# A change to a kernel

A Trainium2 kernel in raw Bass. Each change is traced through the code before it is run; then its result is given, and at the end why.

## The inputs

From the reference program:

~~~python
D_MODEL = 1024
BATCH = 1
SEQ = 512
DEPTH = 2
MEM_LEN = 256
Q_BLOCK = 128
MAX_GROUPS = 8
N_BRANCHES = 4
BRANCH_WIDTH = 256
MLA_HEADS = 4
MLA_NOPE = 64
MLA_ROPE = 32
MLA_V = 64
MLA_Q_RANK = 384
MLA_KV_RANK = 256
ROPE_THETA = 10000.0
SB_HEADS = 4
SB_HEAD_DIM = 64
FOX_HEADS = 4
FOX_HEAD_DIM = 64
MEM_HEADS = 4
MEM_HEAD_DIM = 64
MERGE_RANK = 128
RMS_EPS = 1e-6
LN_EPS = 1e-5
DEEPNORM_ALPHA = (2 * DEPTH) ** 0.25
DEEPNORM_BETA = (8 * DEPTH) ** -0.25
IN_SPLITS = (
    MLA_Q_RANK,
    MLA_KV_RANK,
    MLA_ROPE,
    3 * SB_HEADS * SB_HEAD_DIM,
    3 * FOX_HEADS * FOX_HEAD_DIM,
    FOX_HEADS,
    MEM_HEADS * MEM_HEAD_DIM,
    N_BRANCHES * BRANCH_WIDTH,
    MERGE_RANK,
)
IN_WIDTH = sum(IN_SPLITS)
HEAD_DIM = 64
GRID_W = 64
NQ_A = 4
NKV_A = 2
NQ_B = 4
NKV_B = 2
NH_C = 4
NQ_D = 4
NKV_D = 2
DIFF_DIM = HEAD_DIM // 2
BRANCH_W = 4 * HEAD_DIM
D_MIX = 4 * BRANCH_W
WINDOW = 128
NA_KH = 8
NA_KW = 16
EPS = 1e-6
NEG_INF = -1e30
_drawn_inputs = setup_inputs
def setup_inputs(seed=0):
    out = dict(first_inputs(seed))
    for name, value in second_inputs(seed + 1).items():
        if name != "x":
            out[name + "_2"] = value
    return out
def setup_inputs(seed=0):
    import zlib
    import numpy as np
    out = dict(_drawn_inputs(seed))
    spreads = {}
    factors = {'mem': 5.462,
     'mla_q_norm': 8.0,
     'mla_w_qb': 4.766,
     'mla_kv_norm': 8.0,
     'mla_w_kvb': 3.329,
     'fox_forget_bias': 3.524,
     'w_mem_kv': 5.187,
     'norm_g_2': 4.154,
     'qn_a_2': 8.0,
     'kn_a_2': 8.0,
     'sink_b_2': 8.0,
     'rpb_c_2': 8.0,
     'lam_q2_2': 4.734,
     'lam_k2_2': 8.0,
     'subln_d_2': 8.0,
     'final_g_2': 2.779}
    for name, (base, spread) in spreads.items():
        noise = np.random.default_rng([zlib.crc32(name.encode()), seed]).standard_normal(out[name].shape)
        drawn = base * np.exp(spread * noise) if base else spread * noise
        out[name] = __import__('jax').numpy.asarray(drawn.astype(out[name].dtype))
    for name, factor in factors.items():
        out[name] = (out[name] * factor).astype(out[name].dtype)
    return out
~~~

## The kernel

This version passes the check below. Parts that the changes do not touch are left out, as marked.

~~~python
import itertools
from contextlib import ExitStack
import numpy as np
import concourse.bass as bass
import concourse.mybir as mybir
F32 = mybir.dt.float32
F32R = mybir.dt.float32r
I32 = mybir.dt.int32
ALU = mybir.AluOpType
ACT = mybir.ActivationFunctionType
AXX = mybir.AxisListType.X
P = 128
S = 512
D = 1024
# ... lines 15 to 25 left out
    at = 0
    def put(name, a):
        nonlocal at
        a = np.asarray(a, np.float32)
        if a.shape[0] < P:
            a = np.concatenate([a, np.zeros((P - a.shape[0], a.shape[1]), np.float32)])
        CONST_COLS[name] = (at, at + a.shape[1])
        at += a.shape[1]
        parts.append(a)
# ... lines 35 to 91 left out
    def __init__(self, sem, step=1):
        self.sem, self.step, self.n, self.values = sem, step, 0, {}
    def mark(self, *keys, ends=()):
        self.n += self.step
        for k in keys:
            self.values[k] = self.n
        for use in ends:
            use.ended[self] = self.n
        return self.step
    def at(self, key):
        return self.values.get(key, 0)
class Counted:
    def then_inc(self, sem, n):
        return self
    def wait_ge(self, sem, n):
        return self
# ... lines 108 to 113 left out
class Waits:
    def __init__(self, e):
        self.e, self.seen = e, {}
    def wait_ge(self, signal, value):
        if self.seen.get(signal, 0) < value:
            self.seen[signal] = value
            self.e.wait_ge(signal.sem, value)
class Use:
    def __init__(self, slot, before):
        self.slot, self.before, self.ended = slot, before, {}
# ... lines 124 to 138 left out
def give(*uses):
    for u in uses:
        u.slot.busy, u.slot.since = False, next(GIVEN)
class Step:
    def __init__(self, kind, **at):
# ... lines 144 to 150 stand in the diff
        return 0, 2
    if br in ("mla", "sb", "fox"):
        return 0, i + 1
    if br == "B":
# ... lines 155 to 183 left out
def weights_in_order():
    out = []
    for l in range(2):
        for name, c0, n in (("mq", 2212, 256), ("g3", 3236, 256)):
            out.append((name, 8, n, l, c0))
# ... lines 189 to 193 left out
                                               ("fq", 1440), ("fk", 1696), ("fv", 1952))]
        out.append(("mr", 8, 128, l, 3492))
        out += [("mga", 9, 128, l, 128 * m) for m in range(8)]
# ... lines 197 to 203 stand in the diff
        out += [("wo2a", 6, 256, l, 256 * m) for m in range(4)]
        out.append(("wo2b", 2, D, l, 0))
    return out
WEIGHTS = weights_in_order()
# ... lines 208 to 210 left out
def plan(known):
    steps, measured, table = [], {}, [None]
    def put(kind, **at):
        sets = FUNCTIONS.get(kind)
        if sets and table[0] not in sets:
            table[0] = sets[0]
            steps.append(Step("set", name=sets[0]))
        if kind == "table" and at["n"] == 12:
            table[0] = LOGS
        steps.append(Step(kind, **at))
        return steps[-1]
    banks = [Slot(i) for i in range(8)]
    ALL, G, OB = Ring(banks), Ring(banks[0:3]), Ring(banks[7:8])
    GR, AT = [ALL], Ring(banks[3:7])
# ... lines 225 to 257 left out
    def wdone(j):
        last = next(s for s in reversed(steps) if s.kind == "mm" and s["j"] == j)
# ... lines 260 to 267 left out
    def gemm(mode, j, c0, c1, act, ks, n=S, tile=0, b=None, off=0, start=True):
        if b is None:
            b = GR[0].take()
        yield from pieces(ks, start=start, mode=mode, j=j, c0=c0, c1=c1, act=act, n=n, tile=tile, b=b, off=off)
        return b
    def drain(g):
        while True:
            try:
                next(g)
            except StopIteration as e:
                return e.value
    def run(g):
        last = None
        for x in g:
            if x is not None:
                last = x
        return last
    def features(ep, i, src=()):
# ... lines 286 to 308 left out
    def attention(l, br, front, finish):
# ... lines 310 to 346 left out
        before, late = None, None
# ... lines 348 to 373 left out
    def softmax_front(l, br, c, i, sm, rt):
# ... lines 375 to 396 left out
    def out_gated(u, yc):
        def f(l, br, c, ob):
            ta = TA.take()
            put("out", l=l, br=br, c=c, b=ob, ta=ta, u=u, yc=yc)
            give(ta)
        return [u], f
# ... lines 403 to 405 left out
    def rest_of(g):
        while step(g) is not None:
            pass
    def alongside(tag, main, fill, tail=iter(())):
        GR[0], AT.slots = (Ring(banks[0:2]), banks[2:7]) if tag[0] == "D" else (G, banks[3:7])
# ... lines 411 to 442 left out
    def finish_main(tail):
        rest_of(tail)
        GR[0] = ALL
# ... lines 446 to 639 left out
    for l in range(2):
# ... lines 641 to 648 left out
        box = {}
        tail = alongside(f"mem{l}", attention(l, "mem", softmax_front, out_gated(u, 6)), mla_proj(l, box))
        u_before, u, box = u, box["u"], {}
        def then(tail, *uses, f=None):
            yield from tail
            give(*uses)
            if f:
                f()
# ... lines 657 to 662 left out
        tail = then(tail, u_before, f=(lambda: put("mkreload")) if l == 0 else None)
        tail = alongside(f"mla{l}", attention(l, "mla", softmax_front, out_gated(u, 0)), sb_proj(), tail)
        u_before, u, box = u, box["u"], {}
        tail = alongside(f"sb{l}", attention(l, "sb", stick_front, out_gated(u, 2)), fox_proj(l, box), then(tail, u_before))
        u_before, u = u, box["u"]
        tail = then(tail, u_before)
        tail = alongside(f"fox{l}", attention(l, "fox", softmax_front, out_gated(u, 4)), merge_most(l), tail)
# ... lines 670 to 673 left out
        for m in range(8):
            if m % 4 == 0:
                w = wnext("mgb")
            drain(merge_term(l, m, 2, w, 0, 128 * (m % 4), False))
# ... lines 678 to 700 left out
        for m in range(4):
            w = wnext("wo")
            for i in range(4):
                b = drain(gemm("tok", w, 0, 256, ("m", l), range(8), tile=i))
# ... lines 705 to 713 left out
    def project(l, br, box):
# ... lines 715 to 751 left out
        for n in range(3):
# ... lines 753 to 755 left out
            c0 = 128 * (n % 2)
# ... lines 757 to 775 left out
    def out_partial(l):
        for m in range(4):
            w = wnext("wo2a")
            for i in range(4):
                b = yield from gemm("tok", w, 0, 256, ("y2", l), range(6), tile=i)
                put("acc", l=l, m=m, i=i, b=b)
                give(b)
                yield
            wdone(w)
    for l in range(2):
        box, tail = {}, iter(())
        run(project(l, "A", box))
# ... lines 788 to 793 stand in the diff
            def scaled():
                held.append(GR[0].take())
                put("dsquares", l=l, c=c, b=held[0], ta=ta)
# ... lines 797 to 800 left out
            def gated():
                put("dsplit", l=l, c=c, ta=ta)
                give(ta)
# ... lines 804 to 841 stand in the diff
                put("xstore2", l=l, i=i, x=X[i])
            put("rms1", ep=3 + l, i=i, x0=X0)
            yield
            put("rms2", ep=3 + l, i=i)
            done.add(i)
            yield
            if l:
# ... lines 849 to 855 stand in the diff
            late.append(last_tile(i))
            advance_all(late)
        wdone(first["w"])
        if l == 0:
            def last_features(i):
                while i not in done:
# ... lines 862 to 872 left out
def bcast(src, l, n, p=P):
    row = src[l:l + 1, 0:n]
    return bass.AP(row.tensor, row.offset, [[0, p], [1, n]])
def rows(src):
    return src.rearrange("(k p) c -> p k c", p=P)
# ... lines 878 to 881 left out
def build(nc, ctx, a, out):
    def sb(name, shape, dt=F32):
        return ctx.enter_context(nc.sbuf_tensor(name, shape, dt))
    cst = sb("cst", [P, CONSTS.shape[1]])
    xh, xl = sb("xh", [P, 8, S], F32R), sb("xl", [P, 8, S], F32R)
    yh, yl = sb("yh", [P, 8, S], F32R), sb("yl", [P, 8, S], F32R)
    wr = sb("wr", [P, 2, 2048])
    wh, wl = sb("wh", [P, 2, 2048], F32R), sb("wl", [P, 2, 2048], F32R)
    setA = sb("setA", [P, 5120])
    setB = sb("setB", [P, 4096])
# ... lines 892 to 898 stand in the diff
    small = sb("small", [P, 3, 32])
    fwh, fwl = sb("fwh", [P, 8, 36], F32R), sb("fwl", [P, 8, 36], F32R)
    mrh, mrl = sb("mrh", [P, S], F32R), sb("mrl", [P, S], F32R)
    lam, sub, qna8, nsink = sb("lam", [P, 2]), sb("sub", [P, 2]), sb("qna8", [P, 2]), sb("nsink", [P, 2, 4])
    ls = sb("ls", [P, 4])
    stats = sb("stats", [P, 4, 36])
    banks = [ctx.enter_context(nc.psum_tensor(f"pb{i}", [P, S], F32)) for i in range(8)]
    def C(name, p0=0, p1=P):
# ... lines 907 to 926 left out
    zrow = setA[0:60, 2560:2816].rearrange("p (l c) -> p l c", l=2)
    lamt = setA[:, 2816:3072].rearrange("p (l f c) -> p l f c", l=2, f=4)
    pos_i = setA[0:96, 0:512].bitcast(I32)
    pos, ang, kk, red = (setA[0:96, 512 * i:512 * (i + 1)] for i in (1, 2, 3, 4))
    cos1, sin1 = tabs[0:96, 0, :], tabs[0:96, 1, :]
    tbf = tbias[:, :, :].rearrange("p a c -> p (a c)")
    mk = tbf[:, 0:512].rearrange("p (c s) -> p c s", c=2)
    mv = tbf[:, 512:1024].rearrange("p (c s) -> p c s", c=2)
    kp = setB[0:96, 3584:4096]
# ... lines 936 to 942 stand in the diff
              setA[:, 4096:5120].rearrange("p (t c) -> p t c", t=4))
    def narrow(reg, v0):
        return (reg[:, 0:1024].rearrange("p (c s) -> p c s", c=2), reg[:, 1024:2048].rearrange("p (c s) -> p c s", c=2),
                reg[:, v0:v0 + 1024].rearrange("p (t c) -> p t c", t=4))
    def paired(reg):
# ... lines 948 to 955 stand in the diff
    def pcol(name, k=0, p0=0, p1=P, n=1):
        c0 = names[name] + k
        return par[p0:p1, c0:c0 + n]
# ... lines 959 to 964 left out
        return nc.dram_tensor(name, (S, D), F32, kind="Internal").ap().rearrange("(t p) c -> p t c", p=P)
# ... lines 966 to 968 left out
    XS = [a["x"][0].rearrange("(t p) c -> p t c", p=P), scratch("x1"), scratch("x2"), scratch("x3"), outs]
    def signal(name, step=1):
        return Signal(ctx.enter_context(nc.semaphore(name)), step)
    feat, gemm, logit, turned, heado, aux = (signal(n) for n in ("feat", "gemm", "logit", "turned", "heado", "aux"))
    w_hi, a_hi, a_copy, a_att, a_turn, a_fn = (signal(n) for n in ("w_hi", "a_hi", "a_copy", "a_att", "a_turn", "a_fn"))
    w_lo, a_lo, v_copy, v_att, v_turn, v_fn = (signal(n) for n in ("w_lo", "a_lo", "v_copy", "v_att", "v_turn", "v_fn"))
    w_lo2, y_lo, p_fn = (signal(n) for n in ("w_lo2", "y_lo", "p_fn"))
    (d_cst, d_tail, d_mem, d_pos, d_par, d_lam, d_z, d_spread, d_mkvout, d_mkvin, d_fox, d_res, d_store, d_tab) = (
        signal(n, 16) for n in ("d_cst", "d_tail", "d_mem", "d_pos", "d_par", "d_lam", "d_z", "d_spread", "d_mkvout",
# ... lines 978 to 987 stand in the diff
    def n_chunks(j):
        return -(-WEIGHTS[j][1] * WEIGHTS[j][2] // 512)
    def pieces_of(j):
        name, kc, n, l, c0 = WEIGHTS[j]
        m = c0 // n
# ... lines 993 to 1009 stand in the diff
                return [((0, 8), (0, n), rows(src[:, c0:c0 + n]), (0, P))]
            return [((0, 8), (64 * k, 64 * k + 64), rows(src[:, c0 + 64 * h:c0 + 64 * h + 64]), (0, P))
                    for k, h in enumerate((0, 2, 1, 3))]
        if name in ("mga", "mgb"):
            up = a["w_merge_up"][l].rearrange("p (n c) -> p n c", n=4)
            c, ns = slice(c0, c0 + n), MERGE_FIRST if name == "mga" else (2,)
            return ([((3 * k, 3 * k + 2), (0, n), rows(a["w_branch"][l, b][:, c]), (0, P)) for k, b in enumerate(ns)] +
                    [((3 * k + 2, 3 * k + 3), (0, n), up[:, b:b + 1, c], (0, P)) for k, b in enumerate(ns)])
        src = (a["w_mem_kv"] if name.startswith("mkv") else a["mla_w_qb"] if name == "qb" else
               a["mla_w_kvb"] if name == "kvb" else a["w_out"] if name == "wo" else a["w_in"])[l]
        return [((0, kc), (0, n), rows(src[:, c0:c0 + n]), (0, P))]
    FIRST2 = next(j for j, x in enumerate(WEIGHTS) if x[0] == "Ag")
    LAST_READ = {}
    for s in STEPS:
        if s.kind == "mm":
            LAST_READ[s["act"][0:2]] = s["b"]
    def tensor_program(e):
        w = Waits(e)
        def weights_ready(j, upto):
            c = (upto - 1) // 512
# ... lines 1030 to 1036 stand in the diff
            elif what == "mem":
                w.wait_ge(a_lo, a_lo.at(("feat", "mem", 1, 1)))
            elif what == "nq":
                w.wait_ge(y_lo, y_lo.at(("normed", act[1], 2)))
            elif what == "nkv":
                w.wait_ge(y_lo, y_lo.at(("normed", act[1], 4)))
            elif what == "mr":
                w.wait_ge(a_lo, a_lo.at(("mergeup", act[1])))
            elif what == "y":
                w.wait_ge(y_lo, y_lo.at(("out", act[1], "fox" if act[2] == 2 else "sb", 1)))
# ... lines 1047 to 1055 stand in the diff
                if l == 0:
                    w.wait_ge(a_copy, a_copy.at(("mkv", 0, 0, 1)))
                    w.wait_ge(v_copy, v_copy.at(("mkv", 0, 1, 1)))
                else:
                    w.wait_ge(d_mkvin, d_mkvin.at("v"))
            elif br == "mla":
                w.wait_ge(v_fn, v_fn.at(("rope1", l, 4)))
                w.wait_ge(a_copy, a_copy.at(("mlav", l, 3)))
            elif br in PAIRED:
                w.wait_ge(v_fn, v_fn.at(("paired", l, br, 2)))
# ... lines 1066 to 1071 left out
        for s in STEPS:
# ... lines 1073 to 1075 left out
            elif k == "feat":
                ep, i, half, b = s["ep"], s["i"], s["half"], s["b"]
                if ep == 0:
                    w.wait_ge(d_x[i], d_x[i].at("x"))
                    src = xres[:, i, :]
                elif ep == "mem":
                    w.wait_ge(d_mem, d_mem.at("mem"))
# ... lines 1083 to 1092 left out
                for q in range(4):
                    c = 128 * (4 * half + q)
                    t = e.transpose(bank(b)[:, 128 * q:128 * q + 128], src[:, c:c + 128], C("ident"))
                t.then_inc(feat.sem, feat.mark(b, ("feat", ep, i, half), ends=s["src"]))
            elif k == "mm":
                j, b, mode, n, tile = s["j"], s["b"], s["mode"], s["n"], s["tile"]
                c0, c1, act = s["c0"], s["c1"], s["act"]
# ... lines 1100 to 1113 stand in the diff
                        r = q + (3 if act[0] == "nkv" else 0)
                        ps = bank(b)[0:c1 - c0, 0:n]
                        lh, ll, rh, rl = h_[:, q, c0:c1], l_[:, q, c0:c1], ah[:, r, 0:n], al[:, r, 0:n]
                    elif mode == "up":
                        ps = bank(b)
                        lh, ll, rh, rl = h_[:, q, c0:c1], l_[:, q, c0:c1], mrh[:, :], mrl[:, :]
# ... lines 1120 to 1197 left out
            elif k == "pv":
# ... lines 1199 to 1211 left out
                t.then_inc(heado.sem, heado.mark(b, *([("heado", l, br, c)] if ih else []), ends=s["t"]))
            elif k == "squares":
                b = s["b"]
                w.wait_ge(d_tail, d_tail.at("tail"))
# ... lines 1216 to 1221 left out
            elif k == "rope1":
                h, b = s["h"], s["b"]
                w.wait_ge(d_tail, d_tail.at("tail"))
# ... lines 1225 to 1258 left out
    def scalar_program(e):
# ... lines 1260 to 1262 left out
        for s in STEPS:
# ... lines 1264 to 1268 left out
            elif k == "cast":
                j, c = s["j"], s["c"]
                c0, c1 = 512 * c, min(512 * c + 512, WEIGHTS[j][1] * WEIGHTS[j][2])
                w.wait_ge(d_w[j % 2], d_w[j % 2].at(j))
# ... lines 1273 to 1341 left out
            elif k == "rroot":
# ... lines 1343 to 1345 left out
                act(tm(s["tm"]), bank(s["b"]), ACT.Ln, 1.0 / s["dim"], C("eps6")).then_inc(a_fn.sem, a_fn.mark())
                w.wait_ge(a_fn, a_fn.n)
                act(tm(s["tm"]), tm(s["tm"]), ACT.Exp, -0.5).then_inc(a_fn.sem, a_fn.mark(("root", s["tm"])))
            elif k == "normed":
                for n in s["grp"]:
                    w.wait_ge(v_fn, v_fn.at(("normed", s["l"], n)))
                    if s["l"]:
                        w.wait_ge(gemm, gemm.at(LAST_READ["y", 0]))
                    else:
                        w.wait_ge(gemm, gemm.at(LAST_READ["mem",]))
                    e.copy(yh[:, n, :], raw(n)).then_inc(a_hi.sem, a_hi.mark(("normed", s["l"], n)))
# ... lines 1357 to 1369 left out
            elif k == "foxsplit":
                w.wait_ge(d_fox, d_fox.at(s["l"]))
                if s["l"]:
                    w.wait_ge(gemm, gemm.at(("fox", 0)))
                src = tm(s["tm"])[:, 0:288].rearrange("p (k c) -> p k c", k=8)
                e.copy(fwh[:, :, :], src).then_inc(a_hi.sem, a_hi.mark(("foxsplit", s["l"])))
            elif k == "foxgate":
# ... lines 1377 to 1384 left out
                act(e_, e_, ACT.Ln, bias=C("one", 0, 36)).then_inc(a_fn.sem, a_fn.mark(("foxgate", s["l"])))
            elif k == "mergeup":
                w.wait_ge(gemm, gemm.at(s["b"]))
                if s["l"]:
                    w.wait_ge(gemm, gemm.at(LAST_READ["y", 0]))
                e.copy(mrh[:, :], bank(s["b"])).then_inc(a_hi.sem, a_hi.mark(("mergeup", s["l"])))
# ... lines 1391 to 1396 left out
            elif k == "xload":
# ... lines 1398 to 1401 left out
                w.wait_ge(heado, heado.at(("heado", l, "fox", 1)))
                w.wait_ge(d_store, d_store.at(("x", l)))
                e.dma_start(xres, XS[l]).then_inc(d_res.sem, d_res.mark())
                if l:
                    e.dma_start(grow, bcast(a["norm_g_2"], 0, D)).then_inc(d_res.sem, d_res.mark())
                e.dma_start(lnp[:, 0, :], bcast(a["ln_gain"], l, D)).then_inc(d_res.sem, d_res.mark())
                e.dma_start(lnp[:, 1, :], bcast(a["ln_bias"], l, D)).then_inc(d_res.sem, d_res.mark(("ln", l)))
            elif k == "merged":
                l, m = s["l"], s["m"]
                w.wait_ge(gemm, gemm.at(LAST_READ["x", l]))
                w.wait_ge(v_fn, v_fn.at(("macc", l, m)))
                w.wait_ge(p_fn, p_fn.at(("macc", l, m)))
                e.mul(xh[:, m, :], macc[:, m, :], 0.5).then_inc(a_hi.sem, a_hi.mark(("merged", l, m)))
            elif k == "norm_x":
                l, i, st = s["l"], s["i"], stats[:, s["i"], :]
                if s["n"] == 0:
                    w.wait_ge(v_fn, v_fn.at(("aggr", l, i)))
                    act(st[:, 26:27], st[:, 25:26], ACT.Ln, 1.0, C("eps5")).then_inc(a_fn.sem, a_fn.mark())
# ... lines 1420 to 1425 left out
            elif k == "rms1":
# ... lines 1427 to 1439 left out
                act(st[:, 32:33], st[:, 30:31], ACT.Ln, 1.0 / D, C("eps6")).then_inc(a_fn.sem, a_fn.mark())
# ... lines 1441 to 1486 left out
            elif k == "turn" and s["half"]:
# ... lines 1488 to 1492 left out
                t = e.copy(turns(t_)[:, lo:hi, 128 * i:128 * i + 128],
                           bank(b)[:, 0:128 * (hi - lo)].rearrange("p (j c) -> p j c", c=128))
                t.then_inc(a_turn.sem, a_turn.mark((t_, i), ends=(b,)))
            elif k == "out":
                l, br, c = s["l"], s["br"], s["c"]
                w.wait_ge(v_fn, v_fn.at(("gated", s["ta"])))
                if br == "mem":
                    w.wait_ge(gemm, gemm.at(LAST_READ["y", 0] if l else LAST_READ["mem",]))
# ... lines 1501 to 1507 stand in the diff
                for g, v in s["sq"].free():
                    w.wait_ge(g, v)
                t = act(tm(s["sq"]), bank(s["b"]), ACT.Square)
                t.then_inc(a_fn.sem, a_fn.mark(("square", s["sq"]), ends=(s["b"],)))
            elif k == "qnormed":
                w.wait_ge(aux, aux.at(s["b"]))
                x = tm(s["sq"])
                act(x, bank(s["b"]), ACT.Ln, 1.0 / 64, C("eps6")).then_inc(a_fn.sem, a_fn.mark())
                w.wait_ge(a_fn, a_fn.n)
                act(x, x, ACT.Exp, -0.5).then_inc(a_fn.sem, a_fn.mark(("root", s["sq"])))
            elif k == "vcopy":
                w.wait_ge(gemm, gemm.at(s["b"]))
                for g, v in s["tm"].free():
                    w.wait_ge(g, v)
                t = e.copy(tm(s["tm"]), bank(s["b"]))
# ... lines 1523 to 1534 stand in the diff
                w.wait_ge(v_fn, v_fn.at(("dout", s["l"], s["c"])))
                for g, v in s["ta"].free():
                    w.wait_ge(g, v)
                act(tm(s["ta"]), tmpz[:, :], ACT.Square).then_inc(a_fn.sem, a_fn.mark(("square", s["ta"])))
            elif k == "dsquares":
                w.wait_ge(aux, aux.at(s["b"]))
                x = tm(s["ta"])
                act(x, bank(s["b"]), ACT.Ln, 1.0 / 64, C("eps6")).then_inc(a_fn.sem, a_fn.mark())
                w.wait_ge(a_fn, a_fn.n)
                act(x, x, ACT.Exp, -0.5).then_inc(a_fn.sem, a_fn.mark(("root", s["ta"])))
# ... lines 1545 to 1552 stand in the diff
            x = nwt[:, :]
            for g, n in tn.free():
                w.wait_ge(g, n)
# ... lines 1556 to 1579 left out
        for s in STEPS:
# ... lines 1581 to 1584 left out
            elif k == "cast" and s["c"] % 2 == 0:
                j, c = s["j"], s["c"]
                c0, c1 = 512 * c, min(512 * c + 512, WEIGHTS[j][1] * WEIGHTS[j][2])
# ... lines 1588 to 1590 left out
            elif k == "feat":
                ep, i, half, b = s["ep"], s["i"], s["half"], s["b"]
                w.wait_ge(a_hi, a_hi.at(b))
# ... lines 1594 to 1596 left out
                t.then_inc(a_lo.sem, a_lo.mark(("feat", ep, i, half), ends=(b,)))
            elif k == "table":
                n = s["n"]
                magic = float(1.5 * 2 ** 23)
                if n == 0:
# ... lines 1602 to 1604 left out
                    e.tensor_scalar(ang, pos, C("invf", 0, 96), None, ALU.mult).then_inc(v_fn.sem, v_fn.mark())
                w.wait_ge(v_fn, v_fn.n)
                if n < 12:
                    period = TWO_PI * (1 << 22, 1 << 11, 1)[n // 4]
                    if n % 4 == 0:
# ... lines 1610 to 1612 left out
                        e.tensor_scalar(kk, kk, magic, None, ALU.subtract).then_inc(v_fn.sem, v_fn.mark())
# ... lines 1614 to 1625 left out
            elif k == "lambdas":
# ... lines 1627 to 1636 left out
                for l in range(2):
                    li = 0.8 - 0.6 * float(np.exp(-0.3 * l))
                    x, one = lam[:, l:l + 1], slice(l, l + 1)
                    e.tensor_tensor(x, ls[:, 2 * l:2 * l + 1], ls[:, 2 * l + 1:2 * l + 2], ALU.subtract).then_inc(
# ... lines 1641 to 1647 left out
            elif k == "head" and s["part"] == "q":
# ... lines 1649 to 1651 left out
                if br in BEFORE:
                    w.wait_ge(heado, heado.at(("heado", l, BEFORE[br], 1)))
                if br == "sb":
                    w.wait_ge(y_lo, y_lo.at(("normed", l, 4)))
# ... lines 1656 to 1664 left out
            elif k == "value" and s["i"] % 2 == 0:
                l, br, i, b = s["l"], s["br"], s["i"], s["b"]
                w.wait_ge(gemm, gemm.at(b))
                w.wait_ge(heado, heado.at(("heado", l, BEFORE[br], 1)))
# ... lines 1669 to 1718 left out
                        t = e.tensor_tensor(QKV["mla"][1][64:96, q, :], src[64:96, :], t2[64:96, :], ALU.add)
                        t.then_inc(v_fn.sem, v_fn.mark(("rope1", l, h), ends=(s["tm"],)))
                else:
                    t = e.tensor_tensor(QKV["mla"][0][0:96, h - 1, :], src, t2, ALU.add)
# ... lines 1723 to 1789 left out
            elif k == "norm_x":
# ... lines 1791 to 1800 left out
                elif n == 2:
                    w.wait_ge(a_fn, a_fn.at(("lnapplied", l, i)))
                    w.wait_ge(d_res, d_res.at(("ln", l)))
# ... lines 1804 to 1807 left out
            elif k == "rms2":
# ... lines 1809 to 1811 left out
                w.wait_ge(d_res, d_res.at(("ln", 1) if ep == 2 else ("grow", ep - 3)))
# ... lines 1813 to 1815 left out
            elif k == "qk":
# ... lines 1817 to 1821 left out
                for half, (b, p) in enumerate(zip(s["b"], s["e"])):
# ... lines 1823 to 1838 left out
                    e.tensor_tensor_reduce(probs(p)[:, 0:n], ps, m, -SCALE.get(br, 1.0), least, ALU.add, ALU.min, nm).then_inc(
# ... lines 1840 to 1886 left out
                    t = e.scalar_tensor_tensor(d[:, dg], mask_cols("after", 384, 512), 1.0, d[:, dg], ALU.is_lt, ALU.mult)
# ... lines 1888 to 1900 left out
            elif k == "rturn":
                l, c, b, x = s["l"], s["c"], s["b"], s["u"]
                w.wait_ge(aux, aux.at(b))
                if s["br"] == "D":
                    if c:
                        w.wait_ge(a_hi, a_hi.at(("dsplit", l, c - 1)))
                        w.wait_ge(a_lo, a_lo.at(("dsplit", l, c - 1)))
# ... lines 1908 to 1912 left out
            elif k == "out":
                l, br, c, b, ta = s["l"], s["br"], s["c"], s["b"], s["ta"]
                w.wait_ge(heado, heado.at(b))
                for g, v in ta.free():
                    w.wait_ge(g, v)
                w.wait_ge(v_fn, v_fn.at(("gate", s["u"]) if br == "sb" else ("scaled", l, br, c)))
# ... lines 1919 to 1931 left out
            elif k == "rope2":
# ... lines 1933 to 1935 left out
                dst = src if br == "A" else k_ if n == 2 else q_[:, n, :]
# ... lines 1937 to 1939 left out
                w.wait_ge(d_tab, d_tab.at((l, br)))
                e.tensor_tensor(t2, bank(b), tabs[:, 1, :], ALU.mult).then_inc(v_fn.sem, v_fn.mark(ends=(b,)))
                e.tensor_tensor(src, src, tabs[:, 0, :], ALU.mult).then_inc(v_fn.sem, v_fn.mark(("turned", l, br, n)))
                w.wait_ge(v_fn, v_fn.n)
# ... lines 1944 to 1950 stand in the diff
            elif k == "qnormed":
                l, n, x, src = s["l"], s["n"], tm(s["sq"]), tm(s["src"])
                q_, k_, _ = QKV["A"]
# ... lines 1954 to 1957 left out
                t.then_inc(v_fn.sem, v_fn.mark(("paired", l, "A", n), ends=(s["sq"], s["src"])))
            elif k == "vturn":
                l, br, b = s["l"], s["br"], s["b"]
                w.wait_ge(feat, feat.at(b))
                if br in BEFORE:
                    w.wait_ge(heado, heado.at(("heado", l, BEFORE[br], 1)))
                t = e.tensor_copy(QKV[br][2], bank(b).rearrange("p (t c) -> p t c", t=4))
                t.then_inc(v_copy.sem, v_copy.mark(("vturn", l, br), ends=(b,)))
# ... lines 1966 to 1972 stand in the diff
            elif k == "dout":
                l, c, b = s["l"], s["c"], s["b"]
                w.wait_ge(heado, heado.at(b))
                w.wait_ge(v_fn, v_fn.at(("scaled", l, "D", c)))
                t = e.tensor_tensor(tmpz[:, :], bank(b), tmpz[:, :], ALU.mult)
                t.then_inc(v_fn.sem, v_fn.mark(("dout", l, c), ends=(b,)))
            elif k == "dgate":
# ... lines 1980 to 1984 left out
                t.then_inc(v_fn.sem, v_fn.mark(("dgate", l, c), ends=(s["u"],)))
# ... lines 1986 to 1989 left out
            elif k == "dsplit":
                l, c = s["l"], s["c"]
                w.wait_ge(v_fn, v_fn.at(("dnewton", s["ta"])))
                w.wait_ge(v_fn, v_fn.at(("dgate", l, c)))
# ... lines 1994 to 2000 stand in the diff
                c = slice(512 * m, 512 * m + 512)
                w.wait_ge(gemm, gemm.at(b))
                w.wait_ge(v_fn, v_fn.at(("acc", l, i)))
                for g, v in s["x"].free():
                    w.wait_ge(g, v)
                t = e.tensor_tensor(xres[:, i, c], xacc[:, i, c], bank(b), ALU.add)
                t.then_inc(v_fn.sem, v_fn.mark(("sum", l, i, m), ends=(b,)))
    def gpsimd_program(e):
        w = Waits(e)
        def own():
            w.wait_ge(w_lo2, w_lo2.n)
            w.wait_ge(y_lo, y_lo.n)
            w.wait_ge(p_fn, p_fn.n)
        for s in STEPS:
# ... lines 2015 to 2018 left out
            elif k == "cast" and s["c"] % 2:
                j, c = s["j"], s["c"]
                c0, c1 = 512 * c, min(512 * c + 512, WEIGHTS[j][1] * WEIGHTS[j][2])
# ... lines 2022 to 2025 left out
            elif k == "zeros":
                l = s["l"]
                own()
                w.wait_ge(heado, heado.at(("heado", l, "mla", 1)))
                e.memset(QKV["fox"][0], 0.0).then_inc(p_fn.sem, p_fn.mark())
                w.wait_ge(p_fn, p_fn.n)
                e.memset(QKV["fox"][1], 0.0).then_inc(p_fn.sem, p_fn.mark(("zeros", l)))
            elif k == "normed":
                l = s["l"]
                for n in s["grp"]:
                    own()
                    w.wait_ge(a_hi, a_hi.at(("normed", l, n)))
                    t = e.tensor_tensor(yl[:, n, :], raw(n), yh[:, n, :].bitcast(F32), ALU.subtract)
                    t.then_inc(y_lo.sem, y_lo.mark(("normed", l, n)))
            elif k == "out":
# ... lines 2041 to 2043 left out
                w.wait_ge(a_hi, a_hi.at(("out", l, br, c)))
                t = e.tensor_tensor(yl[:, n, :], tm(ta), yh[:, n, :].bitcast(F32), ALU.subtract)
                t.then_inc(y_lo.sem, y_lo.mark(("out", l, br, c), ends=(ta,)))
# ... lines 2047 to 2060 left out
            elif k == "bias":
                l, h = s["l"], s["h"]
                own()
                w.wait_ge(d_bias[h], d_bias[h].at((l, h)))
# ... lines 2065 to 2067 left out
    def sync_program(e):
        w = Waits(e)
        def param(name, n, src, p0=0, p1=P):
            t = e.dma_start(par[p0:p1, names[name]:names[name] + n], src, allow_slow_non_contiguous=True)
            t.then_inc(d_par.sem, d_par.mark("par"))
        for s in STEPS:
            k = s.kind
            if k == "begin":
                t = e.dma_start(cst[:, 0:n_head], a["consts"][:, 0:n_head])
                t.then_inc(d_cst.sem, d_cst.mark("head"))
                for i in range(4):
                    t = e.dma_start(xres[:, i, :], a["x"][0][128 * i:128 * i + 128, :])
                    t.then_inc(d_x[i].sem, d_x[i].mark("x"))
            elif k == "load":
# ... lines 2082 to 2089 left out
                for (k0, k1), (c0, c1), src, (p0, p1) in pieces_of(j):
                    e.dma_start(v[p0:p1, k0:k1, c0:c1], src).then_inc(g.sem, g.mark(j))
            elif k == "begin2":
                e.dma_start(pos_i, bcast(a["positions"], 0, S, 96)).then_inc(d_pos.sem, d_pos.mark("pos"))
# ... lines 2094 to 2111 left out
                e.dma_start(cst[:, n_head:], a["consts"][:, n_head:]).then_inc(d_tail.sem, d_tail.mark("tail"))
                t = e.dma_start(memt, a["mem"][0].rearrange("(t p) c -> p t c", p=P))
                t.then_inc(d_mem.sem, d_mem.mark("mem"))
# ... lines 2115 to 2118 left out
            elif k == "mkreload":
                w.wait_ge(heado, heado.at(("heado", 0, "mem", 1)))
                w.wait_ge(d_mkvout, d_mkvout.at("mkv"))
                e.dma_start(tbf[:, 0:512], mkv_scr[0]).then_inc(d_mkvin.sem, d_mkvin.mark())
                e.dma_start(tbf[:, 512:1024], mkv_scr[1]).then_inc(d_mkvin.sem, d_mkvin.mark("v"))
            elif k == "foxw":
# ... lines 2125 to 2127 left out
                for p0 in (0, 32):
                    t = e.dma_start(dst[:, :, p0:p0 + 4], rows(a["w_in"][l][:, 2208:2212]), allow_slow_non_contiguous=True)
                    t.then_inc(d_fox.sem, d_fox.mark(l))
            elif k == "xstore":
# ... lines 2132 to 2135 left out
                t.then_inc(d_store.sem, d_store.mark(("x", l + 1), ends=(x,)))
            elif k == "xstore2":
# ... lines 2138 to 2140 left out
                t.then_inc(d_store.sem, d_store.mark(("x", l + 3), ends=(x,)))
            elif k == "tabs":
                l, br = s["l"], s["br"]
                if br == "A":
                    w.wait_ge(v_fn, v_fn.at(("turned", 0, "D", 2) if l else ("rope1", 1, 4)))
                else:
                    w.wait_ge(v_fn, v_fn.at(("turned", l, "A" if br == "B" else "B", 2)))
                for q in range(2):
                    t = e.dma_start(tabs[:, q, :], a["tables"][ROT[br][1] + q])
                    t.then_inc(d_tab.sem, d_tab.mark((l, br)))
            elif k == "bias":
                l, h, g = s["l"], s["h"], d_bias[s["h"]]
                w.wait_ge(d_spread, d_spread.at("z"))
                w.wait_ge(heado, heado.at(("heado", 1, "mem", 1)))
                w.wait_ge(feat, feat.at(("feat", 2 + l, 3, 1)))
                if l:
                    w.wait_ge(v_att, v_att.at(("masked", 0, "C", 1)))
# ... lines 2158 to 2206 left out
~~~

## The check

Each version is built for the chip and then run in the instruction-level simulator with its race detector on. The run must end, and the outputs must be finite and agree with the reference within bounds. A version can fail by a data race, a semaphore race, a deadlock, NaN or inf, wrong values, a read of memory that it has not written, or a refusal by the build. The simulator fills memory that was never written with NaN and refuses most reads of bytes that still belong to an earlier tile.

## Change 1, to the kernel above

~~~diff
--- before.py
+++ after.py
@@ -144,7 +144,7 @@
         self.kind, self.a = kind, at
     def __getitem__(self, k):
         return self.a[k]
-BEFORE = {"sb": "mem", "fox": "mla", "C": "A", "D": "B"}
+BEFORE = {"sb": "mem", "fox": "mla", "D": "A", "C": "B"}
 PAIRED = ("A", "B", "D")
 def keys_of(br, i):
     if br == "mem":
@@ -197,7 +197,7 @@
         out += [("mgb", 3, 512, l, 512 * m) for m in range(2)]
         out += [("wo", 8, 256, l, 256 * m) for m in range(4)]
     for l in range(2):
-        for br, o in (("A", 0), ("B", 768), ("C", 1536), ("D", 2560)):
+        for br, o in (("A", 0), ("B", 768), ("D", 2560), ("C", 1536)):
             names = ["q", "k", "v", "g"] if br == "C" else ["q", "kv", "g"]
             for i in [len(names) - 1] + list(range(len(names) - 1)):
                 out.append((br + names[i], 8, 256, l, o + 256 * i))
@@ -788,6 +788,8 @@
         first = {}
         def out_diff(l, br, c, ob):
             put("dout", l=l, c=c, b=ob)
+            if c:
+                put("accload", l=l)
             ta = TA.take()
             put("dgate", l=l, c=c, u=u, ta=ta)
             held = []
@@ -804,38 +806,28 @@
             return [nothing, scaled, corrected, gated]
         def part(i, m, k, b=None):
             fresh = b is None
-            return drain(gemm("tok2", first["w"], 512 * m, 512 * m + 512, ("yd", l, k), (k,), tile=i, b=b, start=fresh))
-        for n, br in enumerate("ABCD"):
+            return drain(gemm("tok2", first["w"], 512 * m, 512 * m + 512, ("yc", l, k), (k,), tile=i, b=b, start=fresh))
+        for n, br in enumerate("ABDC"):
             u = box["u"]
             box = {}
-            fill = project(l, "ABCD"[n + 1], box) if br != "D" else out_partial(l)
+            fill = project(l, "ABDC"[n + 1], box) if br != "C" else out_partial(l)
             if br == "B":
                 for h in range(4):
                     put("bias", l=l, h=h)
             if br == "D":
                 att = attention(l, br, diff_front, ([u], out_diff))
             else:
-                att = attention(l, br, softmax_front, out_gated(u, 2 * n))
+                att = attention(l, br, softmax_front, out_gated(u, {"A": 0, "B": 2, "C": 6}[br]))
             tail = alongside(f"{br}{l}", att, fill, tail)
-            if br != "D":
-                def then(tail, u=u, br=br):
-                    yield from tail
-                    give(u)
-                    if br == "C":
-                        put("accload", l=l)
-                tail = then(tail)
-        last = len(steps)
-        while not any(s.kind == "dgate" and s["c"] == 1 for s in steps[last:]):
-            next(tail)
+            def then(tail, u=u, br=br):
+                yield from tail
+                give(u)
+                if br == "D":
+                    put("growload", l=l)
+            tail = then(tail)
+        finish_main(tail)
         first["w"] = wnext("wo2b")
-        GR[0] = ALL
-        for i in range(3):
-            for m in range(2):
-                first[i, m] = part(i, m, 0)
-        rest_of(tail)
-        give(u)
         X0, X = [ER.take() for _ in range(4)], [TT.take() for _ in range(4)]
-        put("growload", l=l)
         late, done = [], set()
         def last_tile(i):
             if l == 0:
@@ -849,7 +841,7 @@
                 put("xstore2", l=l, i=i, x=X[i])
         for i in range(4):
             for m in range(2):
-                b = first.get((i, m)) or part(i, m, 0)
+                b = part(i, m, 0)
                 part(i, m, 1, b)
                 put("sum", l=l, i=i, m=m, b=b, x=X[i])
                 give(b)
@@ -892,7 +884,7 @@
     u = sb("u", [P, 2, 2, S])
     prob = sb("prob", [P, 3, 2048])
     tmp = sb("tmp", [P, 6, S])
-    tmpz, nwt = sb("tmpz", [P, S]), sb("nwt", [P, S])
+    scr = sb("scr", [P, 2 * S])
     tbias = sb("tbias", [P, 2, 896])
     tabs = sb("tabs", [P, 2, S])
     par = sb("par", [P, 32])
@@ -936,7 +928,7 @@
     macc = setB[:, :].rearrange("p (m s) -> p m s", m=8)
     xacc = setA[:, 0:4 * D].rearrange("p (t c) -> p t c", t=4)
     lnp = setA[:, 0:2 * D].rearrange("p (g c) -> p g c", g=2)
-    grow = setA[:, 4 * D:5 * D]
+    tmpz, nwt, grow = scr[:, 0:S], scr[:, S:2 * S], scr[:, :]
     def raw(n):
         return setB[:, 1024 + 512 * n:1536 + 512 * n]
     wide_a = (setA[:, 0:2048].rearrange("p (c s) -> p c s", c=4), setA[:, 2048:4096].rearrange("p (c s) -> p c s", c=4),
@@ -948,8 +940,8 @@
         return (reg[:, 0:1024].rearrange("p (c s) -> p c s", c=2), reg[:, 1024:1536],
                 reg[:, 1536:2048].rearrange("p (t c) -> p t c", t=4))
     QKV = {"mem": (narrow(setB, 3072)[0], mk, mv), "mla": wide_a, "sb": narrow(setB, 3072), "fox": wide_a,
-           "A": paired(setA), "B": paired(setB), "C": narrow(setA, 2048), "D": paired(setB)}
-    biases = [setB[:, 2048 + 896 * h:2944 + 896 * h] if h < 2 else tbias[:, h - 2, :] for h in range(4)]
+           "A": paired(setA), "B": paired(setB), "C": narrow(setB, 2048), "D": paired(setA)}
+    biases = [setB[:, 3072:3968], setA[:, 4096:4992], tbias[:, 0, :], tbias[:, 1, :]]
     ROT = {"A": ("rot16", 0), "B": ("rot32", 2), "D": ("rot16", 4)}
     SCALE = {"mla": float(96 ** -0.5)}
     names = {}
@@ -978,10 +970,11 @@
                                 "d_mkvin", "d_fox", "d_res", "d_store", "d_tab"))
     d_x = [signal(f"d_x{i}", 16) for i in range(4)]
     d_w = [signal(f"d_w{i}", 16) for i in range(2)]
+    d_acc = [signal(f"d_acc{i}", 16) for i in range(4)]
     d_bias = [signal(f"d_bias{i}", 16) for i in range(4)]
     SIGNALS = [feat, gemm, logit, turned, heado, aux, w_hi, a_hi, a_copy, a_att, a_turn, a_fn, w_lo, a_lo, v_copy, v_att,
                v_turn, v_fn, w_lo2, y_lo, p_fn, d_cst, d_tail, d_mem, d_pos, d_par, d_lam, d_z, d_spread, d_mkvout,
-               d_mkvin, d_fox, d_res, d_store, d_tab, *d_x, *d_w, *d_bias]
+               d_mkvin, d_fox, d_res, d_store, d_tab, *d_x, *d_w, *d_acc, *d_bias]
     def weights(j, lo=False):
         _, kc, n = WEIGHTS[j][0:3]
         return (wl if lo else wh)[:, j % 2, 0:kc * n].rearrange("p (k c) -> p k c", k=kc)
@@ -993,17 +986,9 @@
         if j >= FIRST2 and name.startswith("wo2"):
             src = a["w_out_2"][l]
             if name == "wo2b":
-                return [((0, 2), (0, n), src[768 + 128 * s:896 + 128 * s, :].rearrange("(k p) c -> p k c", p=64),
-                         (64 * s, 64 * s + 64)) for s in range(2)]
-            out_ = []
-            for b in range(3):
-                blk = src[256 * b:256 * b + 256, c0:c0 + n]
-                if b == 2:
-                    out_.append(((4, 6), (0, n), rows(blk), (0, P)))
-                else:
-                    out_ += [((2 * b, 2 * b + 2), (0, n), blk[128 * s:128 * s + 128, :].rearrange("(k p) c -> p k c", p=64),
-                              (64 * s, 64 * s + 64)) for s in range(2)]
-            return out_
+                return [((0, 2), (0, n), rows(src[512:768, :]), (0, P))]
+            return [((2 * k, 2 * k + 2), (0, n), src[r + 128 * s:r + 128 * s + 128, c0:c0 + n].rearrange(
+                "(k p) c -> p k c", p=64), (64 * s, 64 * s + 64)) for k, r in enumerate((0, 256, 768)) for s in range(2)]
         if j >= FIRST2:
             src = a["w_in_2"][l]
             if name[0] == "C" or name.endswith("kv"):
@@ -1030,7 +1015,7 @@
             w.wait_ge(w_lo, w_lo.at((j, c - c % 2)))
             if c:
                 w.wait_ge(w_lo2, w_lo2.at((j, c - 1 + c % 2)))
-        def act_ready(act):
+        def act_ready(act, k):
             what = act[0]
             if what == "x":
                 w.wait_ge(a_lo, a_lo.at(("feat", act[1], 3, 1)))
@@ -1047,9 +1032,11 @@
             elif what == "m":
                 w.wait_ge(a_lo, a_lo.at(("merged", act[1], 7)))
             elif what == "y2":
-                w.wait_ge(y_lo, y_lo.at(("out", act[1], "C", 1)))
-            elif what == "yd":
-                w.wait_ge(a_lo, a_lo.at(("dsplit", act[1], act[2])))
+                w.wait_ge(y_lo, y_lo.at(("out", act[1], "B", 1)))
+                if k >= 4:
+                    w.wait_ge(a_lo, a_lo.at(("dsplit", act[1], k - 4)))
+            elif what == "yc":
+                w.wait_ge(y_lo, y_lo.at(("out", act[1], "C", act[2])))
         def heads_ready(l, br):
             if br == "mem":
                 w.wait_ge(v_copy, v_copy.at(("head", l, br, "q", 1)))
@@ -1100,14 +1087,14 @@
                 if s["first"]:
                     for g, v in b.free():
                         w.wait_ge(g, v)
-                act_ready(act)
+                act_ready(act, s["ks"][0])
                 if mode == "fox":
                     w.wait_ge(a_lo, a_lo.at(("foxsplit", act[1])))
                     h_, l_ = fwh, fwl
                 else:
                     h_, l_ = weights(j), weights(j, True)
                     weights_ready(j, s["ks"][-1] * WEIGHTS[j][2] + c1)
-                ah, al = (yh, yl) if act[0] in ("mem", "nq", "nkv", "y", "y2", "yd") else (xh, xl)
+                ah, al = (yh, yl) if act[0] in ("mem", "nq", "nkv", "y", "y2", "yc") else (xh, xl)
                 for q in s["ks"]:
                     tl = slice(128 * tile, 128 * tile + 128)
                     if mode in ("fm", "fox"):
@@ -1501,7 +1488,7 @@
                 elif br in ("mla", "sb", "fox"):
                     w.wait_ge(gemm, gemm.at(LAST_READ["nkv", l]))
                 else:
-                    w.wait_ge(gemm, gemm.at(LAST_READ["yd", 0] if l else LAST_READ["y", 1]))
+                    w.wait_ge(gemm, gemm.at(LAST_READ["yc", 0] if l else LAST_READ["y", 1]))
                 e.copy(yh[:, s["yc"] + c, :], tm(s["ta"])).then_inc(a_hi.sem, a_hi.mark(("out", l, br, c)))
             elif k == "pair" and s["br"] == "A":
                 w.wait_ge(v_copy, v_copy.at(("pair", s["tm"])))
@@ -1523,12 +1510,14 @@
                 t.then_inc(a_copy.sem, a_copy.mark(("vcopy", s["tm"]), ends=(s["b"],)))
             elif k == "accload":
                 l = s["l"]
-                w.wait_ge(heado, heado.at(("heado", l, "C", 1)))
+                w.wait_ge(heado, heado.at(("heado", l, "D", 1)))
                 w.wait_ge(d_store, d_store.at(("x", 2 + l)))
-                e.dma_start(xacc, XS[2 + l]).then_inc(d_res.sem, d_res.mark(("acc", l)))
+                for i in range(4):
+                    e.dma_start(xacc[:, i, :], XS[2 + l][:, i, :]).then_inc(d_acc[i].sem, d_acc[i].mark(l))
             elif k == "growload":
                 l = s["l"]
-                w.wait_ge(heado, heado.at(("heado", l, "C", 1)))
+                w.wait_ge(v_fn, v_fn.at(("dgated", l, 1)))
+                w.wait_ge(a_lo, a_lo.at(("dsplit", l, 1)))
                 src = bcast(a["norm_g_2"], 1, D) if l == 0 else bcast(a["final_g_2"].unsqueeze(0), 0, D)
                 e.dma_start(grow, src).then_inc(d_res.sem, d_res.mark(("grow", l)))
             elif k == "dgate":
@@ -1545,8 +1534,8 @@
             elif k == "dsplit":
                 l, c = s["l"], s["c"]
                 w.wait_ge(v_fn, v_fn.at(("dgated", l, c)))
-                w.wait_ge(gemm, gemm.at(LAST_READ["yd", 0] if l else LAST_READ["y", 1]))
-                e.copy(yh[:, 6 + c, :], tmpz[:, :]).then_inc(a_hi.sem, a_hi.mark(("dsplit", l, c)))
+                w.wait_ge(gemm, gemm.at(LAST_READ["yc", 0] if l else LAST_READ["y", 1]))
+                e.copy(yh[:, 4 + c, :], tmpz[:, :]).then_inc(a_hi.sem, a_hi.mark(("dsplit", l, c)))
     def vector_program(e):
         w = Waits(e)
         def newton_wide(o, v, dim, tn, *key):
@@ -1944,7 +1933,7 @@
                 if br == "B":
                     w.wait_ge(feat, feat.at(("feat", 2 + l, 3, 1)))
                 elif br == "D":
-                    w.wait_ge(heado, heado.at(("heado", l, "B", 1)))
+                    w.wait_ge(heado, heado.at(("heado", l, "A", 1)))
                 ends = (s["tm"],) if br == "A" else (s["tm"], s["src"])
                 t = e.tensor_tensor(dst, src, t2, ALU.add)
                 t.then_inc(v_fn.sem, v_fn.mark(*([] if br == "A" else [("paired", l, br, n)]), ends=ends))
@@ -1966,7 +1955,7 @@
             elif k == "acc":
                 l, m, i, b = s["l"], s["m"], s["i"], s["b"]
                 w.wait_ge(gemm, gemm.at(b))
-                w.wait_ge(d_res, d_res.at(("acc", l)))
+                w.wait_ge(d_acc[i], d_acc[i].at(l))
                 x = xacc[:, i, 256 * m:256 * m + 256]
                 t = e.tensor_tensor(x, x, bank(b)[:, 0:256], ALU.add)
                 t.then_inc(v_fn.sem, v_fn.mark(("acc", l, i), ends=(b,)))
@@ -1994,7 +1983,7 @@
                 z = tmpz[:, :]
                 e.tensor_tensor(z, z, tm(s["ta"]), ALU.mult).then_inc(v_fn.sem, v_fn.mark(("dgated", l, c), ends=(s["ta"],)))
                 w.wait_ge(a_hi, a_hi.at(("dsplit", l, c)))
-                t = e.tensor_tensor(yl[:, 6 + c, :], z, yh[:, 6 + c, :].bitcast(F32), ALU.subtract)
+                t = e.tensor_tensor(yl[:, 4 + c, :], z, yh[:, 4 + c, :].bitcast(F32), ALU.subtract)
                 t.then_inc(a_lo.sem, a_lo.mark(("dsplit", l, c)))
             elif k == "sum":
                 l, i, m, b = s["l"], s["i"], s["m"], s["b"]
~~~

### Trace

1. Hunks in order.
 - BEFORE: D follows A, C follows B.
 - Weight order: A, B, D, C.
 - `out_diff`: `accload` is put when c = 1.
 - `part`: act "yc". The loop runs "ABDC"; C's fill is `out_partial`; `y` slots are A 0, B 2, C 6; `then` wraps every branch and puts `growload` after D. `finish_main(tail)` replaces the hand-made overlap, and `first.get` goes.
 - `scr` of 2*S columns replaces `tmpz` and `nwt`; `grow` is all of `scr`.
 - QKV: C in setB 0:3072, D in setA 0:2048. Biases: setB 3072:3968, setA 4096:4992, tbias 0 and 1.
 - `d_acc`: four semaphores, also added to SIGNALS.
 - `pieces_of`: wo2a takes source rows 0, 256, 768; wo2b takes 512:768.
 - `act_ready(act, k)`: y2 waits B's output, and dsplit for k >= 4; yc waits C's output.
 - `LAST_READ` names change from "yd" to "yc".
 - `accload` is four DMAs; `growload` has new waits; dsplit writes index 4+c; rope2 D waits A; `acc` waits d_acc[i].

2. Weights against activations. y indices are A 0,1; B 2,3; D 4,5 (`yh[:, 4 + c, :]`); C 6,7 (`yc` = 6). In wo2a, `enumerate((0, 256, 768))` gives k = 0,1,2, so chunks 0:2 take rows 0:256, 2:4 take 256:512 and 4:6 take 768:1024. Each is split by p=64 into partition halves, as the removed code did for A, B and D (768 + 128*s). wo2b takes `rows(src[512:768, :])`, the p=128 form that C had. The old "yd" used y slots 6 and 7 with `tok2`; yc sits there too. The four source blocks are each used once, with the right layout.

3. Weight stream. The consumption order is A, B, D, C, then four wo2a, then wo2b. `project(l, "ABDC"[n + 1], box)` follows the same order, `out_partial` runs as C's fill, and `wnext("wo2b")` comes after `finish_main`. The orders agree.

4. SBUF overlaps. A and D are paired(setA), columns 0:2048. B is paired(setB), 0:2048. C is narrow(setB, 2048): q 0:1024, k 1024:2048, v 2048:3072. Bias 0 starts at 3072, so it touches neither B nor C. Bias 1, setA 4096:4992, lies above xacc (0:4096) and above A and D. The old `grow` there is gone. `scr` has the total size of the two buffers it replaces.

5. Who protects setB for C? The printed q path waits `heado.at(("heado", l, BEFORE[br], 1))`, now B's last head product, and `value` has the same wait. For layer 1, does B overwrite C's layer-0 q and k (setB 0:2048)? Rope2 B waits `feat(2 + l, 3, 1)` = feat(3,3,1). That transpose needs the tile-3 residual, which needs the yc matmuls of C. B's `vturn` waits feat(b) of a product of those features. Closed. Scalar's share of C's head writes is left out; the printed vector ones use the table.

6. setA for D: rope2 D waits `("heado", l, "A", 1)`, and `vturn` waits BEFORE["D"] = A. Then `accload` overwrites 0:4096 once `heado` (D, 1) is met. That is D's last PV product; D's score matmuls precede it on TensorE, and the Trainium skill's TensorE page states that matmuls complete in program order. A's reads are earlier still. Layer 1's A writes setA after reads of xacc by `sum`; the chain sum, rms, features(3), A's gemms orders them.

7. d_acc counts. Layer 0: each d_acc[i] gets one DMA, value 16 under key 0; layer 1: 32 under key 1. `acc` waits d_acc[i] for its own tile i and reads only `xacc[:, i, ...]`. With one semaphore per tile and layers far apart, no DMA on the same semaphore is in flight beside another. The source waits `d_store.at(("x", 2 + l))`: ("x",2) from xstore at l=1 and ("x",3) from xstore2 at l=0. Closed. d_res loses the acc increment and its users read marked totals, so the totals follow.

8. Is `grow` in `scr` written while tmpz or nwt is live? First use: `xload` at l=1 loads norm_g_2 after fox's last head. The printed nwt use is inside `newton_wide`, whose first-half roots feed the normed activations consumed well before fox ends. In the second half, `growload` waits `("dgated", l, 1)` and `a_lo ("dsplit", l, 1)`. The last touch of tmpz is vector's `yl[:, 4 + c, :]` subtraction, which carries that a_lo mark and which itself waits scalar's a_hi copy. dsplit also waits `("dnewton", ta)`, so nwt is finished. C uses `out_gated` on ta, with no printed tmpz use.
 Later writers: layer 1's A newton and D's rturn come after rms2, whose result feeds the features they depend on. rms2 waits `("grow", ep - 3)`. Closed.

9. Position of `growload`: `then` puts it after D's tail, hence after `gated` has put dsplit for c = 1. That tail is handed to C's `alongside`, and `finish_main` drains what is left in the same l, so l binds correctly, and `then` keeps D's u by its default argument `u=u`. Scalar meets dsplit first and growload later, and vector needs nothing from growload before dgated. No cycle here.

10. y2 ordering. For k < 4 the wait is `y_lo ("out", l, "B", 1)`; y_lo grows in gpsimd order, so A is included. For k = 4 and 5 the wait is dsplit 0 or 1, taken from `s["ks"][0]`. If one step held ks (4,5), only dsplit 0 would be awaited and index 5 would be open; with (3,4,5), neither. How `pieces` cuts ks is left out. The formula `k - 4` fits one k per step, but the printed lines do not settle it.

11. Could TensorE block on dsplit 1 while D's own `dsquares` product is behind it in its queue? That needs the fill's k = 5 step to come before the tail's `scaled`. The interleaving in `alongside` is left out. D's tail now runs during C, and the fill starts with four k values that do not need D. The earlier form had the same shape: the fill waited on C's final output, which C's tail produced. No printed line shows the cycle.

12. Banks. Under D, GR is banks 0:2, shared by project C and `scaled`'s held bank. A gemm takes one bank, and the second is left for `held`; whether project C holds two at once is not printed. Under C, GR has three banks for out_partial (one at a time: take, acc, give) and D's held bank. Bank 2 may still be busy in D's AT ring, which leaves two, enough.

13. WAR on y. Layer 1's dsplit and out copies wait `LAST_READ["yc", 0]`, the last output matmuls of layer 0, after all y2. Layer 0 waits `LAST_READ["y", 1]`. yc matmuls wait `y_lo ("out", l, "C", act[2])`, marked by gpsimd after scalar's a_hi, so both halves are in place.

14. Bias timing. The DMA for bias 0 and bias 1 waits feat(2+l,3,1), after macc (setB) and fox's v (setA 4096:5120) are finished, and for l=1 after `masked 0 C 1`. Nothing else is printed in those columns until C reads them. Closed.

15. Weighing: every printed dependency closes. The riskiest new accesses are the y2 reads of yh/yl 4 and 5, closed by `w.wait_ge(a_lo, a_lo.at(("dsplit", act[1], k - 4)))` if each step carries one k, and the grow load over tmpz, closed by the a_lo dsplit wait. Remaining doubt lies in the unseen `pieces` (a race) and `alongside` (a deadlock). The forecast is a pass.

Verdict before the run: it passes the check (chance of passing: 73 in 100).

### Result

The version passed the check. It also gave the right result on a Trainium2 chip.

## Why change 1 passed

A near version failed with a semaphore race:

~~~text
SemaphoreRace: DVE (I-11933) waits for semaphore $132 d_res >= 128, which can be met by Activation (I-14621) (incremented it to 128) and also by Activation (I-14637) (incremented it to 144): on hardware the wait may pass after either.
~~~

From that version to this one:

~~~diff
--- before.py
+++ after.py
@@ -971,8 +971,9 @@
     d_x = [signal(f"d_x{i}", 16) for i in range(4)]
     d_w = [signal(f"d_w{i}", 16) for i in range(2)]
+    d_acc = [signal(f"d_acc{i}", 16) for i in range(4)]
     d_bias = [signal(f"d_bias{i}", 16) for i in range(4)]
     SIGNALS = [feat, gemm, logit, turned, heado, aux, w_hi, a_hi, a_copy, a_att, a_turn, a_fn, w_lo, a_lo, v_copy, v_att,
                v_turn, v_fn, w_lo2, y_lo, p_fn, d_cst, d_tail, d_mem, d_pos, d_par, d_lam, d_z, d_spread, d_mkvout,
-               d_mkvin, d_fox, d_res, d_store, d_tab, *d_x, *d_w, *d_bias]
+               d_mkvin, d_fox, d_res, d_store, d_tab, *d_x, *d_w, *d_acc, *d_bias]
     def weights(j, lo=False):
         _, kc, n = WEIGHTS[j][0:3]
@@ -1512,5 +1513,6 @@
                 w.wait_ge(heado, heado.at(("heado", l, "D", 1)))
                 w.wait_ge(d_store, d_store.at(("x", 2 + l)))
-                e.dma_start(xacc, XS[2 + l]).then_inc(d_res.sem, d_res.mark(("acc", l)))
+                for i in range(4):
+                    e.dma_start(xacc[:, i, :], XS[2 + l][:, i, :]).then_inc(d_acc[i].sem, d_acc[i].mark(l))
             elif k == "growload":
                 l = s["l"]
@@ -1954,5 +1956,5 @@
                 l, m, i, b = s["l"], s["m"], s["i"], s["b"]
                 w.wait_ge(gemm, gemm.at(b))
-                w.wait_ge(d_res, d_res.at(("acc", l)))
+                w.wait_ge(d_acc[i], d_acc[i].at(l))
                 x = xacc[:, i, 256 * m:256 * m + 256]
                 t = e.tensor_tensor(x, x, bank(b)[:, 0:256], ALU.add)
~~~

The place most likely to break is the load of `xacc` beside the load of `grow`. Both are started from the Activation queue: `accload` right after `dout` with c = 1 is put, `growload` once D's tail ends.

In the near version both raised `d_res`, by 16 each. `xload` raises it three times for l = 0 and four times for l = 1, which makes 112. Layer 0's `accload` brings it to 128 and `growload` to 144, the two values in the message. Likely I-14621 is that `accload`, I-14637 `growload` and I-11933 the `acc` wait. `growload` waits only for `dgated` and `dsplit` of D, so nothing printed puts it after the vector engine's `acc` wait or after the increment of `accload`. The message gives the rule: a wait that either increment can meet is a race. The Trainium skill's DMA page gives the chip side: engines finish independently, so a later DMA's early counts can fill an earlier one's.

The passing version moves `accload` to `d_acc[i]`, and `acc` waits `w.wait_ge(d_acc[i], d_acc[i].at(l))`. Each of these gets one DMA per layer.

The kernel before the change shared `d_res` too. Likely it was safe because `acc` ran beside D, ahead of the last `dgated` on the vector engine, and `dsplit` on the Activation queue waits for `dgated` before `growload`. The interleaving is left out.

The trace in hindsight. Step 7 decided it: one DMA per layer on each `d_acc[i]`, 16 and then 32, with each `acc` waiting for its own tile; the recount agrees. It noted that `d_res` loses the acc increment, but it did not say that `growload` on the same semaphore was the danger. Step 8 checked `growload` only for the bytes of `scr`, so the real risk was closed in part. Steps 10, 11 and 12 rested on the left-out `pieces` and `alongside`. The pass settles their doubts for the simulator: no race on y slots 4 and 5, no deadlock over `dsplit` or banks in that build. The right result on the chip is one observation of this version; no chip run of the near version is shown.

To carry over. When a reorder lets two DMAs be in flight together, check whether they raise the same semaphore and whether the later one is ordered after the wait on the earlier one or after the earlier one's increment. If it is ordered after neither, a wait for the earlier one's count alone can be met by either: give each its own semaphore, or put the missing order in.
